# A change to a kernel

A Trainium2 kernel in raw Bass for eight cores. Each change is traced through the code before it is run; then its result is given, and at the end why.

## The inputs

From the reference program:

~~~python
D_MODEL = 1024
BATCH = 8
SEQ = 2048
DEPTH = 1
DEC_BATCH = 128
DEC_SEQ = 8
PAST_LEN = 16384
PAGE_SIZE = 128
RET_HEADS = 4
RET_DK = D_MODEL // RET_HEADS
RET_DV = D_MODEL // RET_HEADS
RET_WIDTH = RET_HEADS * RET_DV
RET_CHUNK = 128
ROPE_BASE = 10000.0
CONV_DIM = D_MODEL
CONV_WIDTH = 3
MEM_LEN = 256
MEM_HEADS = 4
MEM_HEAD_DIM = D_MODEL // MEM_HEADS
MEM_WIDTH = MEM_HEADS * MEM_HEAD_DIM
N_BRANCH = 3
EPS = 1e-6
IN_SIZES = (RET_HEADS * RET_DK, RET_HEADS * RET_DK, RET_WIDTH, RET_WIDTH,
            CONV_DIM, CONV_DIM, CONV_DIM, CONV_DIM,
            MEM_WIDTH, MEM_WIDTH, N_BRANCH * D_MODEL)
IN_TOTAL = sum(IN_SIZES)
kernel_name = 'hybrid_retention_shortconv_memxattn_step'
def setup_inputs(seed: int = 0) -> dict:
    key = jax.random.key(seed)
    ks = jax.random.split(key, 24)
    f32 = jnp.float32
    nrm = lambda k, s, sc: jax.random.normal(k, s, f32) * sc
    return {
        'x_prompt': nrm(ks[0], (BATCH, SEQ, D_MODEL), 1.0),
        'x_sample': nrm(ks[1], (DEC_BATCH, DEC_SEQ, D_MODEL), 1.0),
        'state_ret': nrm(ks[2], (DEPTH, DEC_BATCH, RET_HEADS, RET_DK, RET_DV), 0.5),
        'state_conv': nrm(ks[3], (DEPTH, DEC_BATCH, CONV_WIDTH - 1, CONV_DIM), 1.0),
        'cache_mem_k': nrm(ks[4], (DEPTH, DEC_BATCH, MEM_LEN, MEM_HEADS, MEM_HEAD_DIM), 1.0),
        'cache_mem_v': nrm(ks[5], (DEPTH, DEC_BATCH, MEM_LEN, MEM_HEADS, MEM_HEAD_DIM), 1.0),
        'mem_prompt': nrm(ks[6], (BATCH, MEM_LEN, D_MODEL), 1.0),
        'norm_g': 1.0 + nrm(ks[7], (DEPTH, D_MODEL), 0.02),
        'w_in': nrm(ks[8], (DEPTH, D_MODEL, IN_TOTAL), D_MODEL ** -0.5),
        'b_gate': nrm(ks[9], (DEPTH, N_BRANCH * D_MODEL), 0.02),
        'ret_norm_g': 1.0 + nrm(ks[10], (DEPTH, RET_HEADS, RET_DV), 0.02),
        'conv_w': nrm(ks[11], (DEPTH, CONV_WIDTH, CONV_DIM), CONV_WIDTH ** -0.5),
        'conv_b': nrm(ks[12], (DEPTH, CONV_DIM), 0.02),
        'w_ret_o': nrm(ks[13], (DEPTH, RET_WIDTH, D_MODEL), RET_WIDTH ** -0.5),
        'w_conv_o': nrm(ks[14], (DEPTH, CONV_DIM, D_MODEL), CONV_DIM ** -0.5),
        'w_mem_o': nrm(ks[15], (DEPTH, MEM_WIDTH, D_MODEL), MEM_WIDTH ** -0.5),
        'w_out': nrm(ks[16], (DEPTH, D_MODEL, D_MODEL), D_MODEL ** -0.5),
        'mem_norm_g': 1.0 + nrm(ks[17], (DEPTH, D_MODEL), 0.02),
        'w_mem_kv': nrm(ks[18], (DEPTH, D_MODEL, 2 * MEM_WIDTH), D_MODEL ** -0.5),
        'final_norm_g': 1.0 + nrm(ks[19], (D_MODEL,), 0.02),
    }
~~~

## The kernel

This version passes the check below. Parts that the changes do not touch are left out, as marked.

~~~python
import contextlib
import numpy as np
import concourse.bass as bass
import concourse.mybir as mybir
from concourse.bass_utils import run_bass_kernel_spmd
F32 = mybir.dt.float32
BF16 = mybir.dt.bfloat16
AF = mybir.ActivationFunctionType
ALU = mybir.AluOpType
AX = mybir.AxisListType
NCORES = 8
D = 1024
LP = 2048
NB = 16
LS = 8
NS = NB * LS
NT = LP + NS
NTILE = NT // 128
PAST = 16384
EPS = 1e-6
RC2 = 256
GROUPS = [(0, 512), (512, 512), (1024, 512), (1536, 512), (2048, 128)]
COMPUTE = ('pe', 'act', 'dve', 'pool')
ENGS = ('pe', 'act', 'dve', 'pool', 'sp')
class Buf:
    __slots__ = ('name', 'last_w', 'reads', 'excl')
    def __init__(self, name='', excl=False):
        self.name = name
        self.last_w = None
        self.reads = []
        self.excl = excl
class Op:
    __slots__ = ('eng', 'idx', 'fn', 'waits', 'signal', 'sem', 'val', 'is_dma', 'signo', 'tag')
    def __init__(self, eng, idx, fn, is_dma):
        self.eng = eng
        self.idx = idx
        self.fn = fn
        self.waits = []
        self.signal = False
        self.sem = None
        self.val = 0
        self.is_dma = is_dma
        self.signo = 0
def _flat(x):
    out = []
    for i in x:
        if isinstance(i, (list, tuple)):
            out.extend(_flat(i))
        else:
            out.append(i)
    return out
class Plan:
    def __init__(self):
        self.streams = {e: [] for e in ENGS}
        self.waited = {e: {} for e in ENGS}
        self.waited_dma = {e: {} for e in ENGS}
        self.dma_counts = {}
        self.out_sems = set()
        self.disabled = False
        self.tag = 'init'
    def _dep(self, ev, d, kind):
# ... lines 62 to 78 left out
        ev.waits.append(d)
    def op(self, eng, fn, reads=(), writes=(), dma_sem=None, is_out=False):
        reads = _flat(reads)
        writes = _flat(writes)
        st = self.streams[eng]
        ev = Op(eng, len(st), fn, dma_sem is not None)
        ev.tag = self.tag
        if self.disabled:
            return ev
        best = {}
        def cand(d, kind):
            key = ('d', d.sem) if d.is_dma else ('e', d.eng, kind == 'war')
            cur = best.get(key)
            if cur is None or (d.val > cur[0].val if d.is_dma else d.idx > cur[0].idx):
                best[key] = (d, kind)
        for b in reads:
            if b.last_w is not None:
                cand(b.last_w, 'raw')
            if b.excl:
                for r in b.reads:
                    cand(r, 'war')
        for b in writes:
            if b.last_w is not None:
                cand(b.last_w, 'waw')
            for r in b.reads:
                cand(r, 'war')
        for (d, kind) in best.values():
            self._dep(ev, d, kind)
        for b in reads:
            if not ev.is_dma:
                b.reads = [r for r in b.reads if r.is_dma or r.eng != ev.eng]
            b.reads.append(ev)
        for b in writes:
            b.last_w = ev
            b.reads = []
        if dma_sem is not None:
            v = self.dma_counts.get(dma_sem, 0) + 16
            self.dma_counts[dma_sem] = v
            ev.sem = dma_sem
            ev.val = v
            if is_out:
                self.out_sems.add(dma_sem)
        st.append(ev)
        return ev
    def emit(self, nc):
# ... lines 124 to 130 left out
        with contextlib.ExitStack() as es:
            esem = {e: es.enter_context(nc.semaphore('c_' + e)) for e in COMPUTE}
            dsem = {k: es.enter_context(nc.semaphore('d_%s' % (k,))) for k in self.dma_counts}
# ... lines 134 to 153 left out
def _consts():
    half = 128
    inv = (np.float32(10000.0) ** (-(np.arange(half, dtype=np.float32)) / np.float32(half))).astype(np.float32)
    pos = np.concatenate([np.arange(LP, dtype=np.float32),
                          np.tile(PAST + np.arange(LS, dtype=np.float32), NB)]).astype(np.float32)
# ... lines 159 to 162 left out
    def dec(C):
        idx = np.arange(C, dtype=np.float32)
        diff = idx[:, None] - idx[None, :]
        inner = np.where(diff[None] >= 0, np.exp(lg[:, None, None] * np.maximum(diff, 0.0)[None]), 0.0)
        inner = inner.astype(np.float32)
        qd = np.exp(lg[None, :] * (idx[:, None] + 1.0)).astype(np.float32)
        kd = np.exp(lg[None, :] * (C - 1.0 - idx[:, None])).astype(np.float32)
        cd = np.exp(lg * C).astype(np.float32)
        return inner, qd, kd, cd
# ... lines 172 to 216 left out
def _pack_weights(ws):
    blocks = _wblocks()
    wb = np.empty((len(blocks), 128, 8, 512), dtype=np.float32)
    for i, blk in enumerate(blocks):
        for (name, c0, n, off) in blk:
            part = ws[name][:, c0:c0 + n].reshape(8, 128, n).transpose(1, 0, 2)
            if i < 8:
                wb[i].reshape(128, 4, 8, 128)[:, off // 128] = part
            else:
                wb[i, :, :, off:off + n] = part
    return wb.reshape(len(blocks), 128, 4096)
def build_nc(stop=99, dbg=0):
    consts, CDX, CDS = _consts()
    nc = bass.Bass("TRN2", target_bir_lowering=False)
    def din(name, shape):
        return nc.dram_tensor(name, list(shape), F32, kind="ExternalInput").ap()
    def dout(name, shape):
        return nc.dram_tensor(name, list(shape), F32, kind="ExternalOutput").ap()
# ... lines 235 to 249 left out
    P = Plan()
    with contextlib.ExitStack() as es:
        def sb(name, shape, dt=F32):
            return es.enter_context(nc.sbuf_tensor(name, list(shape), dt))
        def psb(name, shape, dt=F32):
            return es.enter_context(nc.psum_tensor(name, list(shape), dt))
# ... lines 256 to 258 left out
        B_hTt = [[Buf('hTa'), Buf('hTb')] for _ in range(NTILE)]
# ... lines 260 to 263 left out
        NSLOT = 4
# ... lines 265 to 267 left out
        qms = sb("qms", [128, 1024], BF16); pms = sb("pms", [128, 1024], BF16)
        B_mx = Buf('maskX'); B_qx = Buf('qdecX')
# ... lines 270 to 279 left out
        psf = [psb("psf%d" % i, [128, 512], F32) for i in range(6)]
        psh = [psb("psh%d" % i, [128, 1024], BF16) for i in range(2)]
        B_psf = [Buf('psf%d' % i, True) for i in range(6)]
        B_psh = [Buf('psh%d' % i, True) for i in range(2)]
        free_f = list(range(6))
        free_h = list(range(2))
        def falloc():
            return free_f.pop(0)
        def ffree(i):
            free_f.append(i)
        def halloc():
            return free_h.pop(0)
        def hfree(i):
            free_h.append(i)
        class Arena:
            def __init__(self, t, n, rs):
                self.t = t
                self.rs = rs
                self.bufs = [Buf('ar') for _ in range((n + rs - 1) // rs)]
            def view(self, off, size, parts=128):
                return self.t[0:parts, off:off + size], self.bufs[off // self.rs:(off + size - 1) // self.rs + 1]
        AF_N = 4096
        AH_N = 8192
# ... lines 303 to 309 left out
        ssb = sb("ssb", [128, 64])
        stat_i = [0]
        def stat():
            i = stat_i[0] % 8
            stat_i[0] += 1
            return i
# ... lines 316 to 319 left out
        NTF = 4
# ... lines 321 to 327 left out
        def tfa():
            i = tf_i[0] % tf_n[0]
            tf_i[0] += 1
            return i
        NTH = 4
# ... lines 333 to 335 left out
        def tha():
            i = th_i[0] % NTH
            th_i[0] += 1
            return i
        def sl(g):
            return slice(GROUPS[g][0], GROUPS[g][0] + GROUPS[g][1])
        def ld(dst, src, sem, extra=()):
            P.op('sp', lambda e: e.dma_start(out=dst, in_=src), writes=[B_c] + list(extra), dma_sem=sem)
        P.op('pool', lambda e: e.memset(ones[:], 1.0), writes=[B_c])
        P.op('pool', lambda e: e.memset(mhalf[:], -0.5), writes=[B_c])
        P.op('pool', lambda e: e.memset(epsb[:], EPS), writes=[B_c])
        P.op('pool', lambda e: e.memset(epsb4[:], 4.0 * EPS), writes=[B_c])
        B_id = Buf('ident')
        RC = [B_c]
        blocks = _wblocks()
        wstate = {'issued': 0, 'next': 0}
        def wissue(upto, after=()):
            while wstate['issued'] < min(upto, len(blocks)):
                i = wstate['issued']
                s = i % NSLOT
                assert i > 0
                P.op('pool', lambda e, i=i, s=s: e.dma_start(out=wsl[s][:].rearrange("p k n -> p (k n)"), in_=wb[i]),
                     reads=list(after), writes=[B_w[s]], dma_sem='w%d' % s)
                wstate['issued'] += 1
        def wquarter(q, after=()):
            P.op('pool', lambda e: e.dma_start(out=wsl[0][:].rearrange("p k n -> p (k n)")[:, q * 1024:(q + 1) * 1024],
                                               in_=wb[0][:, q * 1024:(q + 1) * 1024]),
                 reads=list(after), writes=[B_w[0][q]], dma_sem='w0q%d' % q)
        def wget():
            i = wstate['next']
            wstate['next'] += 1
            assert i < wstate['done'] + NSLOT
            wissue(i + 1)
            s = i % NSLOT
            return wsl[s], B_w[s]
        def wdone():
            wstate['done'] += 1
            wissue(wstate['done'] + NSLOT)
        wstate['done'] = 0
        def mm(out, lhsT, rhs, start, stop, reads, wbuf):
            P.op('pe', lambda e: e.matmul(out, lhsT=lhsT, rhs=rhs, start=start, stop=stop), reads=reads, writes=[wbuf])
        def tr(out, in_, ident, reads, wbuf):
            P.op('pe', lambda e: e.transpose(out=out, in_=in_, identity=ident), reads=reads + [B_id], writes=[wbuf])
        def rstd_of(sumsq_ap, out_ap, n, bufs, pre=1.0):
            s = 1.0 / (pre * pre)
            P.op('act', lambda e: e.activation(out=out_ap, in_=sumsq_ap, func=AF.Sqrt, bias=epsb[:, 0:1], scale=s / n),
                 reads=bufs + RC, writes=bufs)
            P.op('dve', lambda e: e.reciprocal(out=out_ap, in_=out_ap), reads=bufs, writes=bufs)
        def norm_tile(src_ap, g_tile, gbuf, xi, nparts=128):
            st = stat()
            sa = ssb[:, st * 4:st * 4 + 1]
            sb_ = ssb[:, st * 4 + 1:st * 4 + 2]
            P.op('act', lambda e: e.activation(out=hb[xi][:], in_=xbuf[xi][:], func=AF.Square, accum_out=sa),
                 reads=[B_x[xi]], writes=[B_hb[xi], B_st[st]])
            rstd_of(sa, sb_, D, [B_st[st]])
            P.op('dve', lambda e: e.scalar_tensor_tensor(out=hb[xi][:], in0=xbuf[xi][:], scalar=sb_, in1=g_tile[:],
                                                         op0=ALU.mult, op1=ALU.mult),
                 reads=[B_x[xi], B_st[st], gbuf], writes=[B_hb[xi]])
        def transpose8(xi, dst3, dbufs, dbufs2=None):
            hi = halloc()
            for k in range(8):
                tr(psh[hi][:, k * 128:(k + 1) * 128], hb[xi][:, k * 128:(k + 1) * 128], idb[:], [B_hb[xi]], B_psh[hi])
            src3 = psh[hi][:].rearrange("p (k t) -> p k t", k=8)
            P.op('act', lambda e: e.copy(out=dst3[:, 0:4, :], in_=src3[:, 0:4, :]), reads=[B_psh[hi]], writes=dbufs)
            P.op('dve', lambda e: e.tensor_copy(out=dst3[:, 4:8, :], in_=src3[:, 4:8, :]), reads=[B_psh[hi]],
                 writes=dbufs if dbufs2 is None else dbufs2)
            hfree(hi)
        if stop < 2:
            P.disabled = True
        def xtile_src(t):
            return xp[t * 128:(t + 1) * 128, :] if t < 16 else xs
        P.tag = 'p2'
        NXR = 6
        for i in range(4):
            _v, _b = arF.view(i * 1024, 1024); xbuf.append(_v); B_x.append(_b)
            _v, _b = arH.view(i * 1024, 1024); hb.append(_v); B_hb.append(_b)
        mflat = mgd[:].rearrange("p k t -> p (k t)")
        xr = [mflat[:, i * 2048:(i + 1) * 2048].bitcast(F32) for i in range(6)]
        hr = [mflat[:, 12288 + i * 1024:12288 + (i + 1) * 1024] for i in range(5)]
        B_xr = [Buf('xr') for _ in xr]; B_hr = [Buf('hr') for _ in hr]
        B_scr0 = B_xr + B_hr
        x0 = {'ld': 0, 'n': 0, 'm': 0, 't': 0}
        def x_load(after=()):
            t = x0['ld']
            if t < NTILE:
                x0['ld'] += 1
                P.op('sp', lambda e: e.dma_start(out=xr[t % 6], in_=xtile_src(t)), reads=list(after), writes=[B_xr[t % 6]], dma_sem='x%d' % (t % 6))
        def x_sq():
            t = x0['n']
            x0['n'] += 1
            c = 32 + t
            sa = ssb[:, c:c + 1]
            P.op('act', lambda e: e.activation(out=hr[t % 5], in_=xr[t % 6], func=AF.Square, scale=1.0 / 32, accum_out=sa),
                 reads=[B_xr[t % 6]], writes=[B_hr[t % 5], B_xs[t]])
            P.op('pool', lambda e: e.tensor_scalar(out=sa, in0=sa, scalar1=EPS, scalar2=None, op0=ALU.add), reads=[B_xs[t]], writes=[B_xs[t]])
            P.op('pool', lambda e: e.tensor_tensor(out=sa, in0=sa, in1=mhalf[:, 0:1], op=ALU.pow), reads=[B_xs[t]] + RC, writes=[B_xs[t]])
        def x_mul():
            t = x0['m']
            x0['m'] += 1
            sa = ssb[:, 32 + t:33 + t]
            P.op('dve', lambda e: e.scalar_tensor_tensor(out=hr[t % 5], in0=xr[t % 6], scalar=sa, in1=gaux[:], op0=ALU.mult, op1=ALU.mult),
                 reads=[B_xr[t % 6], B_xs[t], B_gaux], writes=[B_hr[t % 5]])
            if t == 1:
                for _ in range(4):
                    x_load(after=[B_xs[2]])
            elif t > 1:
                x_load()
        def x_tr():
            t = x0['t']
            x0['t'] += 1
            hi = halloc()
            for k in range(8):
                tr(psh[hi][:, k * 128:(k + 1) * 128], hr[t % 5][:, k * 128:(k + 1) * 128], idb[:], [B_hr[t % 5]], B_psh[hi])
            src3 = psh[hi][:].rearrange("p (k t) -> p k t", k=8)
            dst3 = hT[:, :, t * 128:(t + 1) * 128]
            P.op('dve', lambda e: e.tensor_copy(out=dst3[:, 0:5, :], in_=src3[:, 0:5, :]), reads=[B_psh[hi]], writes=[B_hTt[t][0]])
            P.op('act', lambda e: e.copy(out=dst3[:, 5:8, :], in_=src3[:, 5:8, :]), reads=[B_psh[hi]], writes=[B_hTt[t][1]])
            hfree(hi)
        B_xs = [Buf('xs') for _ in range(NTILE)]
        B_k = Buf('svec'); B_k2 = Buf('qdecS')
        P.op('act', lambda e: e.activation(out=ssb[:, 60:61], in_=epsb[:, 0:1], func=AF.Square), reads=[B_c], writes=[Buf('dummy')])
        x_load()
        idv = tf[5][:, 0:128]
        P.op('sp', lambda e: e.dma_start(out=idv, in_=c_ident), writes=[B_tf[5]], dma_sem='c1')
        x_load()
        P.op('sp', lambda e: e.dma_start(out=gaux[:], in_=norm_g.partition_broadcast(128)), writes=[B_gaux], dma_sem='gaux')
        x_load()
        x_load()
        P.op('sp', lambda e: e.dma_start(out=svec[:], in_=svec_in), writes=[B_k], dma_sem='c2')
        P.op('dve', lambda e: e.tensor_copy(out=idb[:], in_=idv), reads=[B_tf[5]], writes=[B_id])
        W4 = [w[:].rearrange("p k n -> p (k n)").rearrange("p (q k c) -> p q k c", q=4, k=8) for w in wsl]
        def tile_mm(f, q, t):
            c0 = (t % 4) * 128
            for k in range(8):
                mm(psf[f][:, c0:c0 + 128], W4[0][:, q, k, :], hT[:, k, t * 128:(t + 1) * 128], k == 0, k == 7, [B_hTt[t], B_w[0][q]], B_psf[f])
        wquarter(0, after=[B_xr[0]])
        x_sq()
        wquarter(2)
        x_sq()
        wquarter(1)
        x_mul()
        x_sq()
        wquarter(3)
        x_mul()
        x_sq()
        fu0 = falloc()
        x_tr()
        tile_mm(fu0, 0, 0)
        x_mul()
        x_tr()
        tile_mm(fu0, 0, 1)
        x_mul()
        x_tr()
        tile_mm(fu0, 0, 2)
        x_tr()
        tile_mm(fu0, 0, 3)
        P.op('dve', lambda e: e.tensor_scalar(out=hbg[:], in0=bg, scalar1=0.5, scalar2=None, op0=ALU.mult),
             reads=[B_k], writes=[B_k])
        RC = RC + [B_k]
        RCq = RC + [B_k2]
        def project_items(bidx, first, hook=None):
            for j in range(4):
                W, BW = wget()
                for c2 in range(2):
                    fc = j * 2 + c2
                    for g in range(5):
                        P.tag = 'proj%d' % bidx
                        n = GROUPS[g][1]
                        fg = falloc()
                        for k in range(8):
                            mm(psf[fg][:, 0:n], W[:, k, 256 + c2 * 128:256 + (c2 + 1) * 128], hT[:, k, sl(g)], k == 0, k == 7,
                               [B_hT, BW], B_psf[fg])
                        fy = falloc()
                        for k in range(8):
                            mm(psf[fy][:, 0:n], W[:, k, c2 * 128:(c2 + 1) * 128], ob[:, k, sl(g)], k == 0, k == 7,
                               [B_ob[k][g], BW], B_psf[fy])
                        ti = tfa()
                        bcol = bidx * 8 + fc
                        P.op('act', lambda e, fg=fg, ti=ti, n=n, bcol=bcol: e.activation(
                            out=tf[ti][:, 0:n], in_=psf[fg][:, 0:n], func=AF.Tanh, bias=hbg[:, bcol:bcol + 1], scale=0.5),
                            reads=[B_psf[fg]] + RC, writes=[B_tf[ti]])
                        ffree(fg)
                        if first:
                            P.op('dve', lambda e, fy=fy, ti=ti, n=n, fc=fc, g=g: e.scalar_tensor_tensor(
                                out=mgd[:, fc, sl(g)], in0=tf[ti][:, 0:n], scalar=1.0, in1=psf[fy][:, 0:n],
                                op0=ALU.add, op1=ALU.mult),
                                reads=[B_tf[ti], B_psf[fy]], writes=[B_mg[fc][g]] + B_scr0)
                        else:
                            t2 = tfa()
                            P.op('dve', lambda e, fy=fy, ti=ti, t2=t2, n=n: e.scalar_tensor_tensor(
                                out=tf[t2][:, 0:n], in0=tf[ti][:, 0:n], scalar=1.0, in1=psf[fy][:, 0:n],
                                op0=ALU.add, op1=ALU.mult),
                                reads=[B_tf[ti], B_psf[fy]], writes=[B_tf[t2]])
                            P.op('pool', lambda e, t2=t2, n=n, fc=fc, g=g: e.tensor_tensor(
                                out=mgd[:, fc, sl(g)], in0=tf[t2][:, 0:n], in1=mgd[:, fc, sl(g)], op=ALU.add),
                                reads=[B_tf[t2], B_mg[fc][g]], writes=[B_mg[fc][g]])
                        ffree(fy)
                        if c2 == 1 and g == 4:
                            wdone()
                            if hook is not None:
                                hook(j)
                        yield fc, g
        def pull(it, n):
            for _ in range(n):
                if next(it, None) is None:
                    return
        def project_branch(bidx, first, hook=None):
            pull(project_items(bidx, first, hook), 99)
        if stop < 3:
            P.disabled = True
        tf_n[0] = NTF + 6
        scT, BL_scT = arF.view(0, 256)
# ... lines 548 to 559 left out
        def mem_norm(t):
# ... lines 561 to 571 left out
            P.op('dve', lambda e: e.tensor_scalar(out=sa, in0=sa, scalar1=1.0 / D, scalar2=EPS, op0=ALU.mult, op1=ALU.add),
                 reads=[B_st[st]], writes=[B_st[st]])
            P.op('pool', lambda e: e.tensor_tensor(out=sa, in0=sa, in1=mhalf[:, 0:1], op=ALU.pow), reads=[B_st[st]] + RC, writes=[B_st[st]])
            P.op('dve', lambda e: e.scalar_tensor_tensor(out=memb[t], in0=memx[t], scalar=sa, in1=gaux[:], op0=ALU.mult, op1=ALU.mult),
                 reads=B_memx[t] + [B_st[st], B_gaux], writes=B_memb[t])
        def mem_norm_t(t):
            hi = halloc()
            for k in range(8):
                tr(psh[hi][:, k * 128:(k + 1) * 128], memb[t][:, k * 128:(k + 1) * 128], idb[:], B_memb[t], B_psh[hi])
            src3 = psh[hi][:].rearrange("p (k t) -> p k t", k=8)
            P.op('dve', lambda e: e.tensor_copy(out=memT[:, :, t * 128:(t + 1) * 128], in_=src3), reads=[B_psh[hi]], writes=BL_memT)
            hfree(hi)
        def conv_item(c, g, W, BW, pi, po, slot=None, banks=()):
            if True:
                P.tag = 'conv'
                n = GROUPS[g][1]
                def grp(si, q):
                    if q in banks:
                        if slot:
                            slot(si, 1)
                        return banks[q]
                    f = falloc()
                    if slot:
                        slot(si, 0)
                    for k in range(8):
                        mm(psf[f][:, 0:n], W[:, q, k, :], hT[:, k, sl(g)], k == 0, k == 7, [B_hTg[g], BW[q]], B_psf[f])
                    if slot:
                        slot(si, 1)
                    return f
                fcu = grp(0, 0)
                fcc = grp(1, 2)
                t_cu = tfa()
                P.op('act', lambda e, fcu=fcu, t_cu=t_cu, n=n: e.copy(out=tf[t_cu][:, 0:n], in_=psf[fcu][:, 0:n]),
                     reads=[B_psf[fcu]], writes=[B_tf[t_cu]])
                ffree(fcu)
                if g < 4:
                    pb, Bp = pre[pi], B_pre[pi]
                    if g == 0:
                        P.op('pool', lambda e, pb=pb: e.memset(pb[:, 0:2], 0.0), writes=Bp)
                    else:
                        P.op('dve', lambda e, pb=pb, po=po: e.tensor_copy(out=pb[:, 0:2], in_=pre[po][:, 512:514]),
                             reads=B_pre[po], writes=Bp)
                    cur = pb[:, 2:514]; m1 = pb[:, 1:513]; m2 = pb[:, 0:512]
                    def v3(a):
                        return a
                else:
                    pb, Bp = preS, BL_preS
                    P.op('pool', lambda e, c=c: e.tensor_copy(out=preS[:, :, 0:2],
                                                              in_=scT[:, c, :].rearrange("p (b r) -> p b r", r=2)),
                         reads=BL_scT, writes=Bp)
                    cur = pb[:, :, 2:10]; m1 = pb[:, :, 1:9]; m2 = pb[:, :, 0:8]
                    def v3(a):
                        return a.rearrange("p (b t) -> p b t", t=8)
                P.op('dve', lambda e, fcc=fcc, t_cu=t_cu, n=n, cur=cur, v3=v3: e.tensor_tensor(
                    out=cur, in0=v3(psf[fcc][:, 0:n]), in1=v3(tf[t_cu][:, 0:n]), op=ALU.mult),
                    reads=[B_psf[fcc], B_tf[t_cu]], writes=Bp)
                ffree(fcc)
                t_cv = tfa()
                P.op('act', lambda e, t_cv=t_cv, cur=cur, n=n, c=c, v3=v3: e.activation(
                    out=v3(tf[t_cv][:, 0:n]), in_=cur, func=AF.Identity, bias=cbias[:, c:c + 1], scale=cw[:, 2, c:c + 1]),
                    reads=Bp + RC, writes=[B_tf[t_cv]])
                fcb = grp(2, 1)
                P.op('dve', lambda e, t_cv=t_cv, m1=m1, n=n, c=c, v3=v3: e.scalar_tensor_tensor(
                    out=v3(tf[t_cv][:, 0:n]), in0=m1, scalar=cw[:, 1, c:c + 1], in1=v3(tf[t_cv][:, 0:n]),
                    op0=ALU.mult, op1=ALU.add), reads=Bp + [B_tf[t_cv]] + RC, writes=[B_tf[t_cv]])
                P.op('dve', lambda e, t_cv=t_cv, m2=m2, n=n, c=c, v3=v3: e.scalar_tensor_tensor(
                    out=v3(tf[t_cv][:, 0:n]), in0=m2, scalar=cw[:, 0, c:c + 1], in1=v3(tf[t_cv][:, 0:n]),
                    op0=ALU.mult, op1=ALU.add), reads=Bp + [B_tf[t_cv]] + RC, writes=[B_tf[t_cv]])
                fcg = grp(3, 3)
                t_th = tfa()
                P.op('act', lambda e, fcg=fcg, t_th=t_th, n=n: e.activation(
                    out=tf[t_th][:, 0:n], in_=psf[fcg][:, 0:n], func=AF.Silu),
                    reads=[B_psf[fcg]], writes=[B_tf[t_th]])
                ffree(fcg)
                P.op('dve', lambda e, fcb=fcb, t_cv=t_cv, n=n: e.tensor_tensor(
                    out=tf[t_cv][:, 0:n], in0=psf[fcb][:, 0:n], in1=tf[t_cv][:, 0:n], op=ALU.mult),
                    reads=[B_psf[fcb], B_tf[t_cv]], writes=[B_tf[t_cv]])
                ffree(fcb)
                P.op('pool', lambda e, t_cv=t_cv, t_th=t_th, n=n, c=c, g=g: e.tensor_tensor(
                    out=ob[:, c, sl(g)], in0=tf[t_cv][:, 0:n], in1=tf[t_th][:, 0:n], op=ALU.mult),
                    reads=[B_tf[t_cv], B_tf[t_th]], writes=[B_ob[c][g]])
                if g == 3:
                    P.op('pool', lambda e, c=c, pb=pb: e.tensor_copy(out=nct[:, c * 2:c * 2 + 2], in_=pb[:, 512:514]), reads=Bp, writes=BL_nct)
                if g == 4:
                    P.op('pool', lambda e, c=c: e.tensor_copy(out=nct[:, 16 + c * 32:16 + (c + 1) * 32].rearrange("p (b r) -> p b r", r=2),
                                                              in_=preS[:, :, 8:10]), reads=Bp, writes=BL_nct)
        wstate['issued'] = 1
        wstate['next'] = 2
        W0, BW0 = W4[0], B_w[0]
        W1, BW1 = W4[1], B_w[1]
        def slot_a(si, post):
            if post and si == 1:
                x_sq()
            elif post and si == 2:
                x_mul()
                x_sq()
                wissue(2)
        conv_item(0, 0, W0, BW0, 0, 0, slot=slot_a, banks={0: fu0})
        P.tag = 'conv'
        fb = {q: falloc() for q in (0, 2, 1, 3)}
        x_tr()
        for t in range(4, 8):
            if t < 7:
                x_mul()
                if t < 6:
                    x_sq()
                x_tr()
            for q in (0, 2, 1, 3):
                tile_mm(fb[q], q, t)
        def x_slot(si, post):
            if si % 2 == 1:
                return
            if not post:
                if x0['t'] < min(NTILE, x0['lim']) and x0['t'] < x0['m']:
                    x_tr()
            else:
                if x0['m'] < x0['n']:
                    x_mul()
                if x0['n'] < NTILE:
                    x_sq()
        x0['lim'] = 0
        conv_item(0, 1, W0, BW0, 0, 0, slot=x_slot, banks=fb)
        for (c, g, lim) in ((1, 0, 10), (1, 1, 12), (0, 2, 14), (1, 2, 16), (0, 3, 17), (1, 3, 17), (0, 4, 17), (1, 4, 17)):
            x0['lim'] = lim
            conv_item(c, g, (W0, W1)[c], (BW0, BW1)[c], c, c, slot=x_slot)
            if (c, g) == (1, 1):
                wissue(3)
            if (c, g) == (1, 2):
                wissue(4)
                P.op('sp', lambda e: e.dma_start(out=qdecS[:].rearrange("p h i -> p (h i)"), in_=c_qdecS.rearrange("h i -> (h i)").partition_broadcast(128)),
                     writes=[B_k2], dma_sem='c3')
        assert x0['t'] == NTILE
        wdone()
        wdone()
        for c in range(2, 8):
            W, BW = wget()
            W = W4[c % NSLOT]
            if 3 <= c < 6:
                mem_norm(c - 3)
            for g in range(5):
                conv_item(c, g, W, BW, g % 2, 1 - g % 2)
                if 4 <= c < 6 and g == 1:
                    mem_norm_t(c - 4)
            wdone()
        P.op('sp', lambda e: e.dma_start(out=ncp, in_=nct[:, 0:16]), reads=BL_nct, dma_sem='o_nc', is_out=True)
        P.op('sp', lambda e: e.dma_start(out=ncs, in_=nct[:, 16:272]), reads=BL_nct, dma_sem='o_nc', is_out=True)
        if stop < 4:
            P.disabled = True
        _v, BL_KT = arF.view(0, 1024); KT = _v.bitcast(BF16).rearrange("p (k m) -> p k m", k=8)
        _v, BL_Vp = arF.view(1024, 1024); Vp = _v.bitcast(BF16).rearrange("p (t d) -> p t d", t=2)
        _v, BL_gs = arF.view(2048, 256); gs = _v
        _v, BL_Ps = arF.view(2304, 128); Ps = _v.bitcast(BF16)
        _v, BL_os = arF.view(2560, 128); osb = _v.bitcast(BF16)
        P.op('pool', lambda e: e.memset(qms[:], 0.0), writes=[B_mx])
        P.op('pool', lambda e: e.memset(pms[:], 0.0), writes=[B_qx])
        kvr = []; kvf = []; B_kvr = []
        for i in range(4):
# ... lines 729 to 733 left out
        NKV = len(kvf)
        kv_next = [0]
        def kv_fill(upto):
            while kv_next[0] < min(upto, 32):
                G = kv_next[0]
                kv_next[0] += 1
                hh, L = G // 8, G % 8
                src = (cmk if L < 4 else cmv)[hh, L % 4]
                ri = G % NKV
                P.op('pool', lambda e, ri=ri, src=src: e.dma_start(out=kvf[ri], in_=src), writes=B_kvr[ri], dma_sem='kv%d' % ri)
        def mem_kv(j):
            P.tag = 'p1'
            W, BW = wget()
            if j < 2:
                for cp in range(2):
                    fi = falloc()
                    for c2 in range(2):
                        c = cp * 2 + c2
                        for k in range(8):
                            mm(psf[fi][:, c2 * 256:c2 * 256 + 256], W[:, k, c * 128:(c + 1) * 128], memT[:, k, :],
                               k == 0, k == 7, BL_memT + [BW], B_psf[fi])
                    ch = j * 4 + cp * 2
                    P.op('dve', lambda e, fi=fi, ch=ch: e.tensor_copy(
                        out=KT[:, ch:ch + 2, :], in_=psf[fi][:].rearrange("p (c m) -> p c m", c=2)),
                        reads=[B_psf[fi]], writes=BL_KT)
                    P.op('act', lambda e, fi=fi, cp=cp: e.copy(out=stg[cp][:], in_=psf[fi][:]), reads=[B_psf[fi]], writes=[B_stg[cp]])
                    ffree(fi)
                    P.op('sp', lambda e, ch=ch, cp=cp: e.dma_start(
                        out=nmk[ch * 128:(ch + 2) * 128, :].rearrange("(c p) m -> p c m", p=128),
                        in_=stg[cp][:].rearrange("p (c m) -> p c m", c=2)), reads=[B_stg[cp]], dma_sem='o_stg%d' % cp, is_out=True)
            else:
                for t in range(2):
                    fi = falloc()
                    for k in range(8):
                        mm(psf[fi][:], memT[:, k, t * 128:(t + 1) * 128], W[:, k, :], k == 0, k == 7, BL_memT + [BW], B_psf[fi])
                    P.op('dve', lambda e, fi=fi, t=t: e.tensor_copy(out=Vp[:, t, (j - 2) * 512:(j - 1) * 512], in_=psf[fi][:]),
                         reads=[B_psf[fi]], writes=BL_Vp)
                    P.op('act', lambda e, fi=fi, t=t: e.copy(out=stg[t][:], in_=psf[fi][:]), reads=[B_psf[fi]], writes=[B_stg[t]])
                    ffree(fi)
                    dst = nmv[t * 128:(t + 1) * 128, (j - 2) * 512:(j - 1) * 512]
                    P.op('sp', lambda e, dst=dst, t=t: e.dma_start(out=dst, in_=stg[t][:]), reads=[B_stg[t]],
                         dma_sem='o_stg%d' % t, is_out=True)
            wdone()
            kv_fill((1, 2, 3, 4)[j])
        project_branch(1, True, hook=mem_kv)
        if stop < 5:
            P.disabled = True
        tf_n[0] = NTF + 4
        B_nm = [[Buf('nm') for _ in range(2)] for _ in range(2)]
# ... lines 783 to 787 left out
        def diag(t, half):
            a = t[:, half * 512:(half + 1) * 512]
            return bass.AP(tensor=a.tensor, offset=a.offset, ap=[a.ap[0], [128, 4], [40, 4], [1, 8]])
        def four(a):
            return a.rearrange("p (j r t) -> p j r t", j=4, r=4)
        wmem = {}
        def mem_w(h):
            if h not in wmem:
                wmem[h] = wget()
            return wmem[h]
        def proj_q(h, g):
            W, BW = mem_w(h)
            qi = tha()
            for dch in range(2):
                fi = falloc()
                for k in range(8):
                    mm(psf[fi][:], W[:, k, dch * 128:(dch + 1) * 128], hT[:, k, sl(g)], k == 0, k == 7, [B_hT, BW], B_psf[fi])
                P.op('act', lambda e, fi=fi, dch=dch: e.activation(out=th_[qi][:, dch * 512:dch * 512 + 512], in_=psf[fi][:], func=AF.Copy, scale=1.0 / 16),
                     reads=[B_psf[fi]], writes=[B_th[qi]])
                ffree(fi)
            return qi
        def proj_g(h, g, ech):
            W, BW = mem_w(h)
            ti = tfa()
            fi = falloc()
            for k in range(8):
                mm(psf[fi][:], W[:, k, 256 + ech * 128:256 + (ech + 1) * 128], hT[:, k, sl(g)], k == 0, k == 7, [B_hT, BW], B_psf[fi])
            P.op('act', lambda e: e.activation(out=tf[ti], in_=psf[fi][:], func=AF.Tanh, scale=0.5),
                 reads=[B_psf[fi]], writes=[B_tf[ti]])
            P.op('dve', lambda e: e.scalar_tensor_tensor(out=tf[ti], in0=tf[ti], scalar=1.0, in1=psf[fi][:], op0=ALU.add, op1=ALU.mult),
                 reads=[B_psf[fi], B_tf[ti]], writes=[B_tf[ti]])
            ffree(fi)
            return ti
        def samp_proj(h):
            P.tag = 'mem_s'
            W, BW = mem_w(h)
            fi = falloc()
            for dch in range(2):
                for k in range(8):
                    mm(psf[fi][:, dch * 128:dch * 128 + 128], W[:, k, dch * 128:(dch + 1) * 128], hT[:, k, LP:NT], k == 0, k == 7, [B_hT, BW], B_psf[fi])
            for dch in range(2):
                P.op('act', lambda e, dch=dch: e.activation(out=diag(qms, dch), in_=four(psf[fi][:, dch * 128:dch * 128 + 128]), func=AF.Copy, scale=1.0 / 16),
                     reads=[B_psf[fi]], writes=[B_mx])
            ffree(fi)
            f2 = falloc()
            for k in range(8):
                mm(psf[f2][:, 0:256], hT[:, k, LP:NT], W[:, k, 256:512], k == 0, k == 7, [B_hT, BW], B_psf[f2])
            P.op('act', lambda e: e.activation(out=gs, in_=psf[f2][:, 0:256], func=AF.Tanh, scale=0.5), reads=[B_psf[f2]], writes=BL_gs)
            P.op('dve', lambda e: e.scalar_tensor_tensor(out=gs, in0=gs, scalar=1.0, in1=psf[f2][:, 0:256], op0=ALU.add, op1=ALU.mult),
# ... lines 837 to 839 left out
        def samp_quad(h, L):
            P.tag = 'mem_s'
            s = L % 4
            G = h * 8 + L
# ... lines 844 to 853 left out
        def samp_soft(h):
            f = sacc[0]
            P.op('dve', lambda e: e.tensor_reduce(out=nm_s, in_=psf[f][:, 0:256], axis=AX.X, op=ALU.max, negate=True),
                 reads=[B_psf[f]], writes=[B_sst])
            P.op('act', lambda e: e.activation(out=Ps, in_=psf[f][:, 0:256], func=AF.Exp, bias=nm_s, scale=1.0, accum_out=rd_s),
                 reads=[B_psf[f], B_sst], writes=BL_Ps + [B_sst])
            ffree(f)
            P.op('dve', lambda e: e.reciprocal(out=rd_s, in_=rd_s), reads=[B_sst], writes=[B_sst])
            P.op('dve', lambda e: e.tensor_scalar(out=Ps, in0=Ps, scalar1=rd_s, scalar2=0.5, op0=ALU.mult, op1=ALU.mult),
                 reads=[BL_Ps, B_sst], writes=BL_Ps)
        def samp_pt(h):
            hi = halloc()
            for mch in range(2):
                tr(psh[hi][:, mch * 128:(mch + 1) * 128], Ps[:, mch * 128:(mch + 1) * 128], idb[:], BL_Ps, B_psh[hi])
            for mch in range(2):
                P.op('dve', lambda e, mch=mch: e.tensor_copy(out=diag(pms, mch), in_=four(psh[hi][:, mch * 128:(mch + 1) * 128])),
                     reads=[B_psh[hi]], writes=[B_qx])
            hfree(hi)
        def samp_out(h):
            f = sacc[0]
            P.op('dve', lambda e: e.tensor_tensor(out=osb, in0=psf[f][:, 0:256], in1=gs, op=ALU.mult),
                 reads=[B_psf[f]] + BL_gs, writes=BL_os)
            ffree(f)
        def samp_fin(h):
            hi = halloc()
            for ech in range(2):
                tr(psh[hi][:, ech * 128:(ech + 1) * 128], osb[:, ech * 128:(ech + 1) * 128], idb[:], BL_os, B_psh[hi])
            P.op('act', lambda e: e.copy(out=ob[:, h * 2:h * 2 + 2, LP:NT], in_=psh[hi][:, 0:256].rearrange("p (c t) -> p c t", c=2)),
                 reads=[B_psh[hi]], writes=[B_ob[h * 2][4], B_ob[h * 2 + 1][4]])
            hfree(hi)
# ... lines 884 to 911 left out
        def p_trans(pi):
            P.tag = 'mem'
            hi = halloc()
            pti = tha()
            for mch in range(2):
                for c in range(4):
                    tr(psh[hi][:, mch * 512 + c * 128:mch * 512 + (c + 1) * 128], th_[pi][:, c * 256 + mch * 128:c * 256 + (mch + 1) * 128],
                       idb[:], [B_th[pi]], B_psh[hi])
            P.op('dve', lambda e: e.tensor_copy(out=th_[pti][:], in_=psh[hi][:]), reads=[B_psh[hi]], writes=[B_th[pti]])
            hfree(hi)
            return pti
        def pv(i, pti, gi):
            h, g = i // 4, i % 4
            P.tag = 'mem'
            for ech in range(2):
                fo = falloc()
                for mch in range(2):
                    mm(psf[fo][:], Vp[:, mch, h * 256 + ech * 128:h * 256 + (ech + 1) * 128],
                       th_[pti][:, mch * 512:mch * 512 + 512], mch == 0, mch == 1, BL_Vp + [B_th[pti]], B_psf[fo])
                P.op('dve', lambda e, ech=ech, fo=fo: e.tensor_tensor(
                    out=ob[:, h * 2 + ech, sl(g)], in0=psf[fo][:], in1=tf[gi[ech]], op=ALU.mult),
                    reads=[B_psf[fo], B_tf[gi[ech]]], writes=[B_ob[h * 2 + ech][g]])
                ffree(fo)
        def samp_step(i):
            h, g = i // 4, i % 4
            samp_quad(h, 2 * g)
            samp_quad(h, 2 * g + 1)
            if g == 1:
                samp_soft(h)
            if g == 3:
                samp_out(h)
        kv_fill(NKV)
        P.tag = 'mem'
# ... lines 945 to 987 left out
        def s_load(upto):
            while pr_next[0] < min(upto, 32):
                n = pr_next[0]
                pr_next[0] += 1
                P.op('sp', lambda e, n=n: e.dma_start(out=pr[n % 4], in_=sret[n]), writes=B_pr[n % 4], dma_sem='ss%d' % (n % 4))
# ... lines 993 to 1028 left out
        def ret_w(h):
            if h not in wret:
                wret[h] = wget() + wget()
            return wret[h]
        def tables(h):
            P.op('sp', lambda e: e.dma_start(out=maskX, in_=c_maskX[h]), writes=[B_mq], dma_sem='hc')
            P.op('sp', lambda e: e.dma_start(out=qdecX, in_=c_qdecX[h].partition_broadcast(128)), writes=[B_mq], dma_sem='hc')
        def load_cs(i):
            g = i % 4
            P.op('sp', lambda e: e.dma_start(out=csb[i % 2][:, 0:512], in_=c_cos[:, sl(g)]), writes=B_csb[i % 2], dma_sem='cs%d' % (i % 2))
            P.op('sp', lambda e: e.dma_start(out=csb[i % 2][:, 512:1024], in_=c_sin[:, sl(g)]), writes=B_csb[i % 2], dma_sem='cs%d' % (i % 2))
        def proj_rot(h, off, rs, n, cs, Bcs, lo, hi_, Bdst):
            WA, BWA, WB, BWB = ret_w(h)
# ... lines 1042 to 1058 left out
        def prot(i, off):
            h, g = i // 4, i % 4
            d = tha()
            proj_rot(h, off, sl(g), 512, csb[i % 2], B_csb[i % 2], th_[d][:, 0:512], th_[d][:, 512:1024], B_th[d])
            return d
        foS = [None]
        def samp_a(h):
            P.tag = 'ret_s'
            WA, BWA, WB, BWB = ret_w(h)
# ... lines 1068 to 1099 left out
        def s_cast(h, s_):
            for pp in range(2):
                n = (h * 4 + s_) * 2 + pp
                P.op('act', lambda e, pp=pp, n=n: e.copy(out=Sqf[:, pp * 1024:(pp + 1) * 1024], in_=pr[n % 4]),
                     reads=B_pr[n % 4], writes=BL_Sqb[pp * 4:(pp + 1) * 4])
        def s_out(h, s_):
            P.tag = 'ret_s'
            if s_ == 0:
                foS[0] = falloc()
                mm(psf[foS[0]][:, 0:256], stmS, vtmS, True, True, [BL_stmS, BL_vtmS], B_psf[foS[0]])
            f = foS[0]
            for dch in range(2):
                for j in range(4):
                    P.op('pe', lambda e, dch=dch, j=j: e.matmul(
                        psf[f][32 * j:32 * j + 32, 0:256], lhsT=qms[:, dch * 512 + (4 * j + s_) * 32:dch * 512 + (4 * j + s_) * 32 + 32],
                        rhs=Sqb[:, j, dch, :], start=False, stop=True, skip_group_check=True),
                        reads=[B_mx, BL_Sqb], writes=[B_psf[f]])
# ... lines 1117 to 1132 left out
        def rms_rows(views, bufs, n, outs, Bo):
            st = stat(); st2 = stat()
            for c in range(n):
                P.op('act', lambda e, c=c: e.activation(out=outs[c], in_=views[c], func=AF.Square, accum_out=ssb[:, st * 4 + c:st * 4 + c + 1]),
                     reads=[bufs[c]], writes=[Bo, B_st[st]])
            P.op('dve', lambda e: e.tensor_scalar(out=ssb[:, st2 * 4:st2 * 4 + n], in0=ssb[:, st * 4:st * 4 + n], scalar1=1.0 / 256, scalar2=EPS,
                                                  op0=ALU.mult, op1=ALU.add), reads=[B_st[st]], writes=[B_st[st2]])
            P.op('pool', lambda e: e.tensor_tensor(out=ssb[:, st2 * 4:st2 * 4 + n], in0=ssb[:, st2 * 4:st2 * 4 + n], in1=mhalf[:, 0:n], op=ALU.pow),
                 reads=[B_st[st2]] + RC, writes=[B_st[st2]])
            return ssb[:, st2 * 4:st2 * 4 + n], B_st[st2]
        def samp_c(h):
            P.tag = 'ret_s'
            f = foS[0]
            rs_, Brs = rms_rows([psf[f][:, 0:256]], [B_psf[f]], 1, [onS], BL_onS)
            def fin():
                P.op('dve', lambda e: e.scalar_tensor_tensor(out=onS, in0=psf[f][:, 0:256], scalar=rs_, in1=gsS, op0=ALU.mult, op1=ALU.mult),
                     reads=[B_psf[f], Brs, BL_gsS], writes=BL_onS)
                ffree(f)
            return fin
        def samp_d(h):
            P.tag = 'ret_s'
            hi = halloc()
            for ech in range(2):
                tr(psh[hi][:, ech * 128:(ech + 1) * 128], onS[:, ech * 128:(ech + 1) * 128], idb[:], BL_onS, B_psh[hi])
            for ech in range(2):
                P.op('act', lambda e, ech=ech: e.activation(out=ob[:, h * 2 + ech, LP:NT], in_=psh[hi][:, ech * 128:(ech + 1) * 128], func=AF.Copy,
                                                            scale=gretT[:, h * 2 + ech:h * 2 + ech + 1]),
                     reads=[B_psh[hi]] + RC, writes=[B_ob[h * 2 + ech][4]])
            hfree(hi)
        def tail(i):
            h, g = i // 4, i % 4
            hi = halloc()
            for ech in range(2):
                for c in range(4):
                    tr(psh[hi][:, ech * 512 + c * 128:ech * 512 + (c + 1) * 128], onb1[:, c, ech * 128:(ech + 1) * 128],
                       idb[:], B_onb1, B_psh[hi])
            for ech in range(2):
                P.op('act', lambda e, ech=ech: e.activation(out=ob[:, h * 2 + ech, sl(g)], in_=psh[hi][:, ech * 512:(ech + 1) * 512], func=AF.Copy,
                                                            scale=gretT[:, h * 2 + ech:h * 2 + ech + 1]),
                     reads=[B_psh[hi]] + RC, writes=[B_ob[h * 2 + ech][g]])
            hfree(hi)
        def qdec(qi, qdi):
            for dch in range(2):
                P.op('pool', lambda e, dch=dch: e.tensor_tensor(
                    out=th_[qdi][:, dch * 512:(dch + 1) * 512].rearrange("p (c i) -> p c i", c=2),
                    in0=th_[qi][:, dch * 512:(dch + 1) * 512].rearrange("p (c i) -> p c i", c=2),
                    in1=qdecX.unsqueeze(1).to_broadcast([128, 2, RC2]), op=ALU.mult),
                    reads=[B_th[qi], B_mq], writes=[B_th[qdi]])
        def vg_tile(WB, BWB, g, c):
            f = falloc()
            for k in range(8):
                mm(psf[f][:], hT[:, k, g * 512 + c * 128:g * 512 + (c + 1) * 128], WB[:, k, :], k == 0, k == 7, [B_hT, BWB], B_psf[f])
            P.op('act', lambda e: e.copy(out=vtm1[:, c, :], in_=psf[f][:, 0:256]), reads=[B_psf[f]], writes=B_vtm1)
            P.op('act', lambda e: e.activation(out=gsg1[:, c, :], in_=psf[f][:, 256:512], func=AF.Silu), reads=[B_psf[f]], writes=B_gsg1)
            ffree(f)
        def k_trans(ki, h):
            hi = halloc()
            for c in range(4):
                for dch in range(2):
                    tr(psh[hi][:, c * 256 + dch * 128:c * 256 + (dch + 1) * 128],
                       th_[ki][:, dch * 512 + c * 128:dch * 512 + (c + 1) * 128], idb[:], [B_th[ki]], B_psh[hi])
            for c in range(4):
                P.op('act', lambda e, c=c: e.activation(
                    out=kdt1[:, c, :], in_=psh[hi][:, c * 256:(c + 1) * 256], func=AF.Copy, scale=kdecX[:, h * 2 + c % 2:h * 2 + c % 2 + 1]),
                    reads=[B_psh[hi]] + BL_kdecX, writes=BL_kdt)
            hfree(hi)
# ... lines 1199 to 1227 left out
        def kv_cast(h, n):
            if n < 7:
                P.op('act', lambda e: e.copy(out=Sbf[(n + 1) % 2].rearrange("p c e -> p (c e)"), in_=S32),
                     reads=[BL_S32], writes=[B_Sbf[(n + 1) % 2]])
            else:
                P.op('sp', lambda e: e.dma_start(out=nrp[h].rearrange("(c p) e -> p c e", p=128), in_=S32.rearrange("p (c e) -> p c e", c=2)),
                     reads=[BL_S32], dma_sem='o_nrp', is_out=True)
# ... lines 1235 to 1252 left out
        def o_norm(fo):
            ov = [psf[fo[c // 2]][:, (c % 2) * 256:(c % 2) * 256 + 256] for c in range(4)]
            rs_, Brs = rms_rows(ov, [B_psf[fo[c // 2]] for c in range(4)], 4, [onb1[:, c, :] for c in range(4)], B_onb1)
            def fin():
                for c in range(4):
                    P.op('dve', lambda e, c=c: e.scalar_tensor_tensor(
                        out=onb1[:, c, :], in0=ov[c], scalar=rs_[:, c:c + 1], in1=gsg1[:, c, :],
                        op0=ALU.mult, op1=ALU.mult), reads=[B_psf[fo[c // 2]], Brs, B_gsg1], writes=B_onb1)
                ffree(fo[0]); ffree(fo[1])
            return fin
        load_cs(0)
        tables(0)
        P.tag = 'ret'
# ... lines 1266 to 1271 left out
        for i in range(16):
            h, g = i // 4, i % 4
            WA, BWA, WB, BWB = ret_w(h)
# ... lines 1275 to 1331 left out
        P.tag = 'ret'
# ... lines 1333 to 1335 left out
        NFX = 10
# ... lines 1337 to 1342 left out
        def xload(t):
            if t < NTILE:
                P.op('sp', lambda e: e.dma_start(out=fx[t % NFX], in_=xtile_src(t)), writes=B_fx[t % NFX], dma_sem='f%d' % (t % NFX))
        P.tag = 'final'
# ... lines 1347 to 1355 left out
        P.tag = 'final'
# ... lines 1357 to 1374 left out
            def fin():
                P.op('dve', lambda e: e.reciprocal(out=sa, in_=sa), reads=[B_st[st]], writes=[B_st[st]])
                P.op('dve', lambda e: e.scalar_tensor_tensor(
                    out=v, in0=v, scalar=sa, in1=gaux[:], op0=ALU.mult, op1=ALU.mult),
                    reads=[B, B_st[st], B_gaux], writes=[B])
                dst = yp[t * 128:(t + 1) * 128, :] if t < 16 else ys
                P.op('sp', lambda e: e.dma_start(out=dst, in_=v), reads=[B],
                     dma_sem='o_f%d' % (t % NFX), is_out=True)
# ... lines 1383 to 1393 left out
_CACHE = {}
def kernel(x_prompt, x_sample, state_ret, state_conv, cache_mem_k, cache_mem_v, mem_prompt,
# ... lines 1396 to 1428 left out
    R = res.results
# ... lines 1430 to 1441 left out
~~~

## The check

Each version is built for the chip and then run in the instruction-level simulator with its race detector on. The run must end, and the outputs must be finite and agree with the reference within bounds. A version can fail by a data race, a semaphore race, a deadlock, NaN or inf, wrong values, a read of memory that it has not written, or a refusal by the build. The simulator fills memory that was never written with NaN and refuses most reads of bytes that still belong to an earlier tile. The race detector takes semaphore waits and drains, with what follows from them, as order. Queue order serves between TensorE's matmuls and transposes, except in the row-tile case below; on another engine it does not order a compute instruction's write after an earlier compute instruction's read, whatever the distance. It also counts as data races, when nothing orders them, two engines on one PSUM bank and 32-partition quadrant, reads included; two matmuls from different row tiles of one tiling mode into one bank and quadrant; and two Pool instructions in which different Q7 cores both read or both write the same 16 partitions, the cores being counted from each operand's start partition. A wait on an engine's compute instruction covers its earlier compute instructions. Most reads of SBUF or PSUM bytes last written under another tensor's name are refused, padding included.

## Change 1, to the kernel above

~~~diff
--- before.py
+++ after.py
@@ -440,7 +440,7 @@
                     x_load(after=[B_xs[2]])
             elif t > 1:
                 x_load()
-        def x_tr():
+        def x_tr(later=False):
             t = x0['t']
             x0['t'] += 1
             hi = halloc()
@@ -448,9 +448,16 @@
                 tr(psh[hi][:, k * 128:(k + 1) * 128], hr[t % 5][:, k * 128:(k + 1) * 128], idb[:], [B_hr[t % 5]], B_psh[hi])
             src3 = psh[hi][:].rearrange("p (k t) -> p k t", k=8)
             dst3 = hT[:, :, t * 128:(t + 1) * 128]
-            P.op('dve', lambda e: e.tensor_copy(out=dst3[:, 0:5, :], in_=src3[:, 0:5, :]), reads=[B_psh[hi]], writes=[B_hTt[t][0]])
-            P.op('act', lambda e: e.copy(out=dst3[:, 5:8, :], in_=src3[:, 5:8, :]), reads=[B_psh[hi]], writes=[B_hTt[t][1]])
+            def evict():
+                if t < 4:
+                    P.op('dve', lambda e: e.tensor_copy(out=dst3, in_=src3), reads=[B_psh[hi]], writes=B_hTt[t])
+                else:
+                    P.op('dve', lambda e: e.tensor_copy(out=dst3[:, 0:5, :], in_=src3[:, 0:5, :]), reads=[B_psh[hi]], writes=[B_hTt[t][0]])
+                    P.op('act', lambda e: e.copy(out=dst3[:, 5:8, :], in_=src3[:, 5:8, :]), reads=[B_psh[hi]], writes=[B_hTt[t][1]])
             hfree(hi)
+            if later:
+                return evict
+            evict()
         B_xs = [Buf('xs') for _ in range(NTILE)]
         B_k = Buf('svec'); B_k2 = Buf('qdecS')
         P.op('act', lambda e: e.activation(out=ssb[:, 60:61], in_=epsb[:, 0:1], func=AF.Square), reads=[B_c], writes=[Buf('dummy')])
@@ -468,6 +475,12 @@
             c0 = (t % 4) * 128
             for k in range(8):
                 mm(psf[f][:, c0:c0 + 128], W4[0][:, q, k, :], hT[:, k, t * 128:(t + 1) * 128], k == 0, k == 7, [B_hTt[t], B_w[0][q]], B_psf[f])
+        P.op('pool', lambda e: e.memset(qms[:], 0.0), writes=[B_mx])
+        fwarm = falloc()
+        def warm(n):
+            for _ in range(n):
+                mm(psf[fwarm][:], qms[:, 0:128], qms[:, 128:640], True, True, [B_mx], B_psf[fwarm])
+        warm(28)
         wquarter(0, after=[B_xr[0]])
         x_sq()
         wquarter(2)
@@ -480,15 +493,20 @@
         x_sq()
         fu0 = falloc()
         x_tr()
+        warm(3)
+        x_sq()
+        x_mul()
+        x_tr()
         tile_mm(fu0, 0, 0)
+        warm(2)
         x_mul()
         x_tr()
         tile_mm(fu0, 0, 1)
-        x_mul()
+        warm(2)
         x_tr()
         tile_mm(fu0, 0, 2)
-        x_tr()
         tile_mm(fu0, 0, 3)
+        ffree(fwarm)
         P.op('dve', lambda e: e.tensor_scalar(out=hbg[:], in0=bg, scalar1=0.5, scalar2=None, op0=ALU.mult),
              reads=[B_k], writes=[B_k])
         RC = RC + [B_k]
@@ -660,21 +678,24 @@
         W0, BW0 = W4[0], B_w[0]
         W1, BW1 = W4[1], B_w[1]
         def slot_a(si, post):
-            if post and si == 1:
+            if post and si == 0:
+                x_mul()
+            elif post and si == 1:
                 x_sq()
             elif post and si == 2:
                 x_mul()
                 x_sq()
                 wissue(2)
+            elif not post and si == 3:
+                x_tr()
         conv_item(0, 0, W0, BW0, 0, 0, slot=slot_a, banks={0: fu0})
         P.tag = 'conv'
         fb = {q: falloc() for q in (0, 2, 1, 3)}
+        x_sq()
         x_tr()
         for t in range(4, 8):
-            if t < 7:
+            if t < 6:
                 x_mul()
-                if t < 6:
-                    x_sq()
                 x_tr()
             for q in (0, 2, 1, 3):
                 tile_mm(fb[q], q, t)
~~~

### Trace

1. The diff, hunk by hunk.
 - `x_tr(later=False)` moves the evacuation into `evict()`. For t < 4, one DVE copy takes all 8 chunks; otherwise the old DVE/ACT split stays. It touches psh, hT and `B_hTt[t]`.
 - A Pool memset of `qms` (`B_mx`) is added, along with `fwarm = falloc()`, `warm(n)` matmuls into `psf[fwarm]`, and `warm(28)`.
 - The prologue is reordered: `warm(3)`, an extra `x_sq`, `x_mul` and `x_tr` moved, two `warm(2)`, then `ffree(fwarm)`.
 - `slot_a` gains `x_mul` at (0, post) and `x_tr` at (3, pre).
 - Before the t = 4..7 loop comes an `x_sq()`. In the loop, `x_mul` and `x_tr` run only for t < 6.

2. Counters in the prologue. Four `x_load` calls put tiles 0..3 in xr[0..3].
 - sq0, sq1, mul0, sq2, mul1. At t == 1, mul1 issues loads 4, 5, 6, 7 into xr[4], xr[5], xr[0], xr[1] with `after=[B_xs[2]]`; sq2 has already been recorded.
 - sq3, tr0, warm(3), sq4, mul2 (load 8 into xr[2]), tr1, tile_mm 0.
 - warm(2), mul3 (load 9 into xr[3]), tr2, tile_mm 1.
 - warm(2), tr3, tile_mm 2, tile_mm 3.
 - State: n=5, m=4, t=4, ld=10. Each tr follows its own mul: tr1 comes after mul1, tr2 after mul2, and tr3 after mul3, which was issued before tr2. Each tile_mm follows its own tr.

3. Could sq4 read a tile that is not loaded? It reads `xr[4]`, whose writer is load 4, issued inside mul1 earlier. `reads=[B_xr[t % 6]]` gives the RAW wait. Its output `hr[4]` is a slot not used before, so nothing there is overwritten.

4. conv_item(0, 0) with `banks={0: fu0}`.
 - `grp(0, 0)` finds q=0 in banks and calls only `slot(0, 1)`: mul4. sq4 is recorded, so `sa` in column 36 is ready through `B_xs[4]`. Load 10 goes to xr[4] after mul4's read.
 - `grp(1, 2)`: post gives sq5, on xr[5] and hr[0]. Tile 0 used hr[0], and tr0 is already recorded; the write carries a WAR on PE.
 - `grp(2, 1)`: post gives mul5 (load 11 into xr[5]), then sq6 on xr[0] (load 6) and hr[1] (tr1 recorded), then `wissue(2)` as before.
 - `grp(3, 3)`: pre gives tr4 on hr[4], after mul4. Post with si 3 matches no branch.
 - State: n=7, m=6, t=5, ld=12.

5. The block after it. `x_sq()` is sq7 on xr[1] (load 7) and hr[2] (tr2 recorded). `x_tr()` is tr5 on hr[0] after mul5.
 - Trip t=4: mul6 (load 12 into xr[0]), tr6, four tile_mm on tile 4, transposed by tr4.
 - Trip t=5: mul7 (load 13 into xr[1]), tr7, tile_mm on tile 5.
 - Trips t=6 and t=7: tile_mm only, on tiles from tr6 and tr7.
 - State: n=8, m=8, t=8, ld=14. The old order gave n=4, m=4, t=4 after the prologue, n=6, m=5 after slot_a, and 8/8/8 after the loop. The state handed to `x_slot` is therefore identical, and its lim schedule and `assert x0['t'] == NTILE` meet the same numbers.

6. Does the 5-slot hr ring overwrite a live tile anywhere? The distance sq(t+5) against tr(t) matters: sq5 after tr0, sq6 after tr1, sq7 after tr2. All hold in program order, and the `B_hr` WAR turns that order into a wait on PE. For xr, load(t+6) follows mul(t) in every case, and sq(t) comes before mul(t). No live slot is lost.

7. The single DVE copy for t < 4. `dst3` is `hT[:, :, t*128:(t+1)*128]`, [128, 8, 128]; `src3` has the same shape over one 2 KiB bank. It reads bf16 from PSUM and writes SBUF, which the Trainium skill allows VectorE at element alignment. `writes=B_hTt[t]` is the list of both halves, and `_flat` opens it. `tile_mm` reads `B_hTt[t]`, both halves, so PE waits for DVE.
 Is the psh bank safe, since `hfree(hi)` precedes `evict()`? With `later` False, `evict()` runs at once, before another `halloc`, so the read is recorded before the next transposes write `B_psh[hi]`. Tile 2 reusing bank 0 takes a WAR on DVE. ACT no longer reads psh there, so ACT cannot collide in that bank. The closures hold per-call `t`, `hi` and `src3`. No call passes `later=True`.

8. The warm matmuls. `qms` is [128, 1024] BF16; `lhsT = qms[:, 0:128]` and `rhs = qms[:, 128:640]` are 128 and 512 columns, and the output is 512 fp32 columns, one bank. The operands are legal: SBUF inputs of one dtype and a PSUM output. Who writes the bytes first? The Pool memset under `B_mx`, over the whole tensor, and `reads=[B_mx]` makes PE wait. All operands are zero, so the bank holds zeros and no engine reads it.

9. Can the warm matmuls damage fu0 or another group? `fwarm` pops bank 0 and `fu0` pops bank 1. A start flag clears bits only in the bank written, by the Trainium skill's PSUM page, so warm(2) between the tile groups of fu0 touches nothing in bank 1. Each `tile_mm` group of 8 is issued whole, with no warm inside it. The 35 warm matmuls write one bank from one engine in full-array form, where TensorE queue order serves.

10. Bank accounting. `ffree(0)` leaves free_f = [2,3,4,5,0] with fu0 = 1 out. conv_item takes at most a few and returns them, and fb then takes four of six. The order of banks rotates, but every printed access goes through `psf[f]` with `B_psf[f]`, so ownership follows the index. The next writer of bank 0 is PE with a start matmul, after PE writers only.

11. The second `memset(qms[:], 0.0)` in the memory stage now follows a first one plus PE reads. Is it ordered? How `_dep` treats Pool-to-Pool WAW is left out. The record of `B_mx.reads` holds the last warm matmul, so the second memset takes a WAR dependency on PE. That matmul itself waited for the first memset, which orders the two memsets without the hidden lines. The printed phases between them never use `qms`; parts of the declarations and `mem_norm` are left out and are not guessed at.

12. Is there a cycle? Every dependency is taken from `last_w` or `reads` recorded earlier, so waits point backward in one global order, and each stream follows that order. The new Pool memset precedes `wquarter(0, after=[B_xr[0]])` and waits for nothing. SP loads 4..7 wait on `B_xs[2]`, made by ACT and Pool instructions issued before. Semaphore values come from the Plan. DMA counts per ring name (`x0`..`x5`) keep their sequence, each load of a slot waiting for that slot's mul.

13. Weighing. The tile counters rejoin the old state, no ring slot is taken early, and the DVE copy covers both hT buffers. The riskiest access is sq5 into `hr[0]` inside slot_a; it is closed by tr0's recorded read, through `writes=[B_hr[t % 5], B_xs[t]]`. Second is the warm read of `qms`, closed by `reads=[B_mx]` after the new memset. The residual doubt is hidden aliasing of `qms` and the hidden dependency code. The forecast is that the version passes.

Verdict before the run: it passes the check (chance of passing: 91 in 100).

### Result

The version passed the check. It also gave the right result on a Trainium2 chip.

## Why change 1 passed

A near version read memory that it had not written, or went out of bounds:

~~~text
RuntimeError: Attempt to read data for sbuf tensor ssb (id: 29) accessed memory that's uninitialized
~~~

From that version to this one:

~~~diff
--- before.py
+++ after.py
@@ -692,4 +692,5 @@
         P.tag = 'conv'
         fb = {q: falloc() for q in (0, 2, 1, 3)}
+        x_sq()
         x_tr()
         for t in range(4, 8):
~~~

The place that could most easily break is the order of `x_sq` and `x_mul`. `x_mul` for tile t reads `sa = ssb[:, 32 + t:33 + t]`, and before that read only `x_sq` for the same t writes that column. `x_mul` itself does not check that n stays ahead of m, and a dependency on `B_xs[t]` exists only if a writer was recorded first.

After `conv_item(0, 0, ...)` the counters stand at n=7, m=6, t=5. The added `x_sq()` before `x_tr()` takes n to 8 and writes column 39. The loop trips t=4 and t=5 then run `x_mul` for tiles 6 and 7, and both columns are written.

The near version lacks only that line. Its n stays 7, so the second loop `x_mul` reads column 39 with no writer recorded. The message names `ssb` as uninitialized, which fits; the column and the instruction are inferred, since the message names neither. In the kernel before the change, `if t < 6:` followed by `x_sq()` inside the loop supplied this square. The change removed it there, so the line outside must replace it. The rule, that unwritten memory may as a rule not be read, comes from the check and the message.

The trace in hindsight. Step 5 decided it: its count puts sq7 before mul7 and returns to n=8, m=8, t=8. It never says that mul7 reads the `ssb` column sq7 writes, and step 13 names `hr[0]` as the riskiest access instead. Step 12 is false in "each load of a slot waiting for that slot's mul": loads 0 to 5 are the first into xr[0] to xr[5] and have no earlier mul to wait for; only loads 6 to 16 do. Step 11 mentions the left-out `_dep`, and step 13 leaves aliasing of `qms` open; the pass settles both for the simulator, and the right result on the chip agrees.

To carry over. When calls in a hand-ordered software pipeline are moved, count each stage's calls at every step and check that the producing stage (`x_sq`) has run for tile t before the consuming one (`x_mul`), besides checking ring-slot reuse.
